# A change to a kernel

A Trainium2 kernel in raw Bass. Each change is traced through the code before it is run; then its result is given, and at the end why.

## The inputs

From the reference program:

~~~python
D_MODEL = 1024
BATCH = 1
SEQ = 1024
DEPTH = 2
GRID_W = 64
CTX_LEN = 256
HEAD_DIM = 64
A_HEADS = (3 * D_MODEL) // (8 * HEAD_DIM)
A_WIDTH = A_HEADS * HEAD_DIM
B_WIDTH = D_MODEL // 4
HYENA_ORDER = 2
C_HEADS = (3 * D_MODEL) // (8 * HEAD_DIM)
C_KV_HEADS = 2
C_WIDTH = C_HEADS * HEAD_DIM
C_KV_WIDTH = C_KV_HEADS * HEAD_DIM
MIX_WIDTH = A_WIDTH + B_WIDTH + C_WIDTH
SPLIT_SIZES = (A_WIDTH, A_WIDTH, A_WIDTH, A_WIDTH, (HYENA_ORDER + 1) * B_WIDTH, B_WIDTH, C_WIDTH, C_KV_WIDTH, C_KV_WIDTH, C_WIDTH)
IN_WIDTH = 4 * A_WIDTH + (HYENA_ORDER + 2) * B_WIDTH + 2 * C_WIDTH + 2 * C_KV_WIDTH
NA_KH = 8
NA_KW = 16
WINDOW = 128
C_BLOCK = 128
ROPE_BASE = 10000.0
HY_EMB = 33
HY_BANDS = (HY_EMB - 1) // 2
HY_FILTER_WIDTH = 64
HY_SHORT = 3
HY_FAST_DECAY = 0.3
HY_SLOW_DECAY = 1.5
HY_TARGET = 1e-2
RMS_EPS = 1e-6
NEG_INF = -1e30
kernel_name = 'hybrid_natten_hyena_swa_prefix_block'
_drawn_inputs = setup_inputs
def setup_inputs(seed: int = 0) -> dict:
    key = jax.random.key(seed)
    ks = jax.random.split(key, 22)
    f32 = jnp.float32
    def nrm(k, shape, s):
        return s * jax.random.normal(k, shape, f32)
    return {
        'x': nrm(ks[0], (BATCH, SEQ, D_MODEL), 1.0),
        'c': nrm(ks[1], (BATCH, D_MODEL), 1.0),
        'ctx': nrm(ks[2], (BATCH, CTX_LEN, D_MODEL), 1.0),
        'c_ctx': nrm(ks[3], (D_MODEL,), 1.0),
        'norm_g': 1.0 + nrm(ks[4], (DEPTH, D_MODEL), 0.02),
        'w_ada': nrm(ks[5], (DEPTH, D_MODEL, 3 * D_MODEL), 0.5 * D_MODEL ** -0.5),
        'b_ada': nrm(ks[6], (DEPTH, 3 * D_MODEL), 0.01),
        'w_in': nrm(ks[7], (DEPTH, D_MODEL, IN_WIDTH), D_MODEL ** -0.5),
        'w_out': nrm(ks[8], (DEPTH, MIX_WIDTH, D_MODEL), MIX_WIDTH ** -0.5),
        'na_rpb': nrm(ks[9], (DEPTH, A_HEADS, 2 * NA_KH - 1, 2 * NA_KW - 1), 0.1),
        'hy_conv_w': nrm(ks[10], (DEPTH, HY_SHORT, (HYENA_ORDER + 1) * B_WIDTH), HY_SHORT ** -0.5),
        'hy_conv_b': nrm(ks[11], (DEPTH, (HYENA_ORDER + 1) * B_WIDTH), 0.01),
        'hy_w1': nrm(ks[12], (DEPTH, HY_EMB, HY_FILTER_WIDTH), 1.0),
        'hy_b1': nrm(ks[13], (DEPTH, HY_FILTER_WIDTH), 0.1),
        'hy_freq1': 1.0 + nrm(ks[14], (DEPTH, HY_FILTER_WIDTH), 0.01),
        'hy_w2': nrm(ks[15], (DEPTH, HY_FILTER_WIDTH, HY_FILTER_WIDTH), HY_FILTER_WIDTH ** -0.5),
        'hy_b2': nrm(ks[16], (DEPTH, HY_FILTER_WIDTH), 0.1),
        'hy_freq2': 1.0 + nrm(ks[17], (DEPTH, HY_FILTER_WIDTH), 0.01),
        'hy_w3': nrm(ks[18], (DEPTH, HY_FILTER_WIDTH, 2 * HYENA_ORDER * B_WIDTH), HY_FILTER_WIDTH ** -0.5),
        'hy_d': nrm(ks[19], (DEPTH, HYENA_ORDER, B_WIDTH), 0.3),
        'sink': nrm(ks[20], (DEPTH, C_HEADS), 1.0),
        'final_g': 1.0 + nrm(ks[21], (D_MODEL,), 0.02),
    }
def setup_inputs(seed=0):
    import zlib
    import numpy as np
    out = dict(_drawn_inputs(seed))
    spreads = {}
    factors = {'ctx': 3.101,
     'norm_g': 4.897,
     'b_ada': 3.219,
     'na_rpb': 53.8,
     'hy_conv_b': 5.076,
     'hy_freq1': 2.859,
     'hy_freq2': 8.0,
     'sink': 8.0,
     'final_g': 7.619}
    for name, (base, spread) in spreads.items():
        noise = np.random.default_rng([zlib.crc32(name.encode()), seed]).standard_normal(out[name].shape)
        drawn = base * np.exp(spread * noise) if base else spread * noise
        out[name] = jnp.asarray(drawn.astype(out[name].dtype))
    for name, factor in factors.items():
        out[name] = (out[name] * factor).astype(out[name].dtype)
    return out
~~~

## The kernel

This version passes the check below. Parts that the changes do not touch are left out, as marked.

~~~python
import math
from contextlib import ExitStack
import numpy as np
import concourse.bass as bass
from concourse import mybir
F32 = mybir.dt.float32
ALU = mybir.AluOpType
ACT = mybir.ActivationFunctionType
P = 128
D = 1024
KC = D // P
SEQ, CTX = 1024, 256
TOK = SEQ + CTX
NT, NTC = SEQ // P, CTX // P
DEPTH = 2
GRID = 64
CH = 256
HD = 64
QSCALE = HD ** -0.5
EPS = 1e-6
NEG = -1e30
# ... lines 22 to 33 stand in the diff
NS_MAIN, NS_CTX = 9, 3
DFT_START = [0, 2, 4, 7, 10, 13, 16, 19, 22]
N_DFT = 25
SQ5, C1, S1 = math.sqrt(0.5), math.cos(math.pi / 8), math.sin(math.pi / 8)
TWO_PI_A, TWO_PI_B = 6.28125, 0.0019340515136718750
# ... lines 39 to 51 left out
def rope_tables():
    pos = np.arange(SEQ)
    row, col = pos // GRID, pos % GRID
# ... lines 55 to 62 left out
def attention_masks():
# ... lines 64 to 68 left out
    rows = np.zeros((P, 10, GRID), np.float32)
# ... lines 70 to 77 left out
def filter_tables(L):
# ... lines 79 to 88 left out
    late = dec[back]
    late[0] = 0.0
    both = np.concatenate([dec, late], 0).reshape(2 * L // P, P, CH)
    return feats, both.transpose(1, 0, 2).astype(np.float32)
def build(nc, A):
    ctx = ExitStack()
    with ctx:
        def sb(name, shape):
            return ctx.enter_context(nc.sbuf_tensor(name, shape, F32))
        act_t = sb("act_t", [P, KC, TOK])
        mix = sb("mix", [P, KC, TOK])
        ring = sb("ring", [P, RING, KC, P])
        R_SIZE = 26000
        region = sb("region", [P, R_SIZE])
        ident = sb("ident", [P, P])
        ones = sb("ones", [P, P])
        condT = sb("condT", [P, KC, 2])
        silu_c = sb("silu_c", [P, KC, 2])
        norm_g = sb("norm_g", [P, DEPTH + 1, KC])
        b_ada = sb("b_ada", [P, DEPTH, N_ADA])
        ada = sb("ada", [P, DEPTH, N_ADA, 2])
# ... lines 110 to 113 left out
        ps = ctx.enter_context(nc.psum_tensor("ps", [P, 8, 512], F32))
        def view(start, *shape):
            n = int(np.prod(shape))
            assert start + n <= R_SIZE, (start, shape)
            v = region[:, start:start + n]
            if len(shape) == 2:
                v = v.rearrange("p (a b) -> p a b", b=shape[1])
# ... lines 121 to 127 stand in the diff
        decay = view(4608, 2 * NT, CH)
        z_tm = view(9216, NT + NTC, CH)
        x1_tm = view(11776, NT + NTC, CH)
        dft_f = view(14336, N_DFT, P)
        dft_i = view(17536, N_DFT, P)
        PAD = TOK + 4
# ... lines 134 to 163 left out
        g_in = view(15616, 2, TOK)
        x_in = view(0, 2, TOK)
        fin = view(2560, 2, SEQ)
        def sem(name):
            return ctx.enter_context(nc.semaphore(name))
# ... lines 169 to 175 stand in the diff
        sq_ready = [sem(f"sq_ready{l}") for l in range(DEPTH + 1)]
        sq_used = [sem(f"sq_used{l}") for l in range(DEPTH + 1)]
        ms_ready, std_ready = sem("ms_ready"), sem("std_ready")
        ada_ready, scaled, h_ready = sem("ada_ready"), per_layer("scaled"), per_layer("h_ready")
        pads_set, dft_in, pc_ready, conv_ready = sem("pads_set"), per_layer("dft_in"), per_layer("pc_ready"), per_layer("conv_ready")
# ... lines 181 to 187 left out
        yt_ready, yt_mm, yt_taken, hyena_done = (per_layer(x) for x in ("yt_ready", "yt_mm", "yt_taken", "hyena_done"))
        v_mm, v_taken, rope_in, rope_done = (per_layer(x) for x in ("v_mm", "v_taken", "rope_in", "rope_done"))
        masks_in, traw_in, qst_zero = per_layer("masks_in"), per_layer("traw_in"), sem("qst_zero")
        qst_ready, s_ready, neg_ready, p_ready = sem("qst_ready"), sem("s_ready"), sem("neg_ready"), sem("p_ready")
        es_ready, pt_ready, pt_dve, pt_act = sem("es_ready"), sem("pt_ready"), sem("pt_dve"), sem("pt_act")
        o_ready, on_ready, ot_ready, ot_taken = sem("o_ready"), sem("on_ready"), sem("ot_ready"), sem("ot_taken")
        unit_step = sem("unit_step")
        g_mm, g_taken, mix_gated = (per_layer(x) for x in ("g_mm", "g_taken", "mix_gated"))
        g_stored = [[sem(f"g_stored{l}_{b}") for b in range(2)] for l in L2]
        g_in_in = [[sem(f"g_in_in{l}_{b}") for b in range(2)] for l in L2]
        xin_in = [[sem(f"xin_in{l}_{b}") for b in range(2)] for l in L2]
        x_stored, fin_ready = sem("x_stored"), sem("fin_ready")
        fin_out = [sem(f"fin_out{b}") for b in range(2)]
        vec_step = sem("vec_step")
# ... lines 202 to 204 left out
        class Steps:
            def __init__(self, eng):
                self.eng, self.open, self.at = eng, {}, {}
            def __call__(self, ins, sem=None):
                s = vec_step if sem is None else sem
                self.at[s.name] = self.at.get(s.name, 0) + 1
                ins.then_inc(s, 1)
                self.open[s.name] = (s, self.at[s.name])
            def join(self):
                for s, n in self.open.values():
                    self.eng.wait_ge(s, n)
# ... lines 216 to 221 stand in the diff
        def taken_before(l, stage):
            return l * TAKEN + dict(pb=0, q=N_PB, k=N_PB + N_Q, out=TAKEN - N_OUT, end=TAKEN)[stage]
        def gate_parts(l):
            return [(b, t, w) for b in range(N_G) for t, w in groups(ntok(l))]
        def done_at(l, stage):
            return STREAM_AT[l, stage]
# ... lines 228 to 250 left out
        before, counted = {}, [0, 0, 0]
# ... lines 252 to 258 left out
        def chunks(sec, ji):
            _, first, n = sec[4][ji]
            return [(i * P, NT + i) for i in range(NTC)] + [(CTX + i * P, first + i) for i in range(n)]
        block = ctx.enter_context(nc.Block())
        @block.sync
# ... lines 264 to 270 stand in the diff
                                 A["weights"][bass.ds(i * RING + s, 1)].rearrange("a p f -> (a p) f")
                                 ).then_inc(slot_in[s], 16)
# ... lines 273 to 284 stand in the diff
                for b in range(2):
                    g.memset(pc_in[:, b, 0:1], 0.0).then_inc(pads_set, 1)
                    g.memset(pc_in[:, b, SEQ + 1:SEQ + 3], 0.0).then_inc(pads_set, 1)
                    g.memset(pc_in[:, b, PAD - 1:PAD], 0.0).then_inc(pads_set, 1)
                pool.dma_start(dft_f, A["dft_f"]).then_inc(dft_in[l], 16)
                pool.dma_start(dft_i, A["dft_i"]).then_inc(dft_in[l], 16)
                pool.wait_ge(conv_ready[l], N_PB)
                pool.wait_ge(tp_ready[l], 4 * len(time_tiles(l)))
                pool.dma_start(w3f, A["w3"][l, 0]).then_inc(fl_in[l], 16)
                pool.dma_start(w3r, A["w3"][l, 1]).then_inc(fl_in[l], 16)
                pool.dma_start(w12, A["w12"][l]).then_inc(fl_in[l], 16)
                conv_n = x_n = 0
                for ji, (isctx, o, ns, nt) in enumerate(jobs(l)):
                    nm = "_ctx" if isctx else ""
                    if o == 0:
                        if isctx:
                            pool.wait_ge(yt_ready[l], 1)
                        pool.dma_start(feats[0:66, 0:nt * P], A["feats" + nm]).then_inc(fl_in[l], 16)
                    if ji:
                        pool.wait_ge(x_taken[l], x_n)
                    pool.dma_start(decay[:, 0:2 * nt], A["decay" + nm]).then_inc(dec_in[l], 16)
                    pool.dma_start(d_row[0:1], A["hy_d"][l, o:o + 1]).then_inc(drow_in[l], 16)
# ... lines 307 to 315 left out
                pool.wait_ge(hyena_done[l], 1)
                pool.dma_start(rope_cs, A["rope"]).then_inc(rope_in[l], 16)
# ... lines 318 to 335 left out
                pool.wait_ge(mix_gated[l], 1)
                for m in range(KC):
                    if m >= 2:
                        pool.wait_ge(block_taken, taken_before(l, "out") + m - 1)
                    pool.dma_start(x_in[:, m % 2], A["x_mid" if l else "x_blocks"][m]).then_inc(xin_in[l][m % 2], 16)
                    if l == 0 and m >= 1:
                        pool.wait_ge(block_taken, taken_before(l, "out") + m)
                        pool.dma_start(A["x_mid"][m - 1], act_t[:, m - 1]).then_inc(x_stored, 16)
                if l == 0:
                    pool.wait_ge(block_taken, taken_before(l, "end"))
                    pool.dma_start(A["x_mid"][KC - 1], act_t[:, KC - 1]).then_inc(x_stored, 16)
            for m in range(KC):
                pool.wait_ge(fin_ready, m + 1)
                pool.dma_start(A["out"][m], fin[:, m % 2]).then_inc(fin_out[m % 2], 16)
# ... lines 350 to 352 left out
        def _(pe):
            mm, tr = nc.tensor.matmul, nc.tensor.transpose
            at = [0]
            def over_blocks(n, emit):
                done = 0
                while done < n:
                    turns, base = (n - done) // RING, at[0] // RING
                    if at[0] % RING == 0 and turns >= 2:
                        with pe.Fori(0, turns) as i:
                            for s in range(RING):
                                pe.wait_ge(slot_in[s], (i + (base + 1)) * 16)
                                emit(i * RING + (done + s), s)
                        done += turns * RING
                        at[0] += turns * RING
                    else:
                        s = at[0] % RING
                        pe.wait_ge(slot_in[s], 16 * (base + 1))
# ... lines 370 to 391 stand in the diff
                    mm(out[:, 0:CH], mats[:, m0], spec[:, slot, 0], start=True, stop=True)
                    return mm(out[:, CH:], mats[:, m0 + 1], spec[:, slot, 0], start=True, stop=True)
                if slot < 2:
                    mm(out[:, 0:CH], mats[:, m0], spec[:, slot, 0], start=True, stop=False)
                    return mm(out[:, 0:CH], mats[:, m0 + 1], spec[:, slot, 1], start=False, stop=True)
                plus, minus = (m0 + 2, m0 + 1) if inverse else (m0 + 1, m0 + 2)
                mm(out, mats[:, m0], spec[:, slot].rearrange("p a c -> p (a c)"), start=True, stop=False,
                   skip_group_check=True)
                mm(out[:, 0:CH], mats[:, plus], spec[:, slot, 1], start=False, stop=False, skip_group_check=True)
                return mm(out[:, CH:], mats[:, minus], spec[:, slot, 0], start=False, stop=True, skip_group_check=True)
            def hyena(l, fill):
                net = taps = bf = xn = wn = 0
                for ji, (isctx, o, ns, nt) in enumerate(jobs(l)):
                    if o == 0:
                        pe.wait_ge(fl_in[l], 16 * (4 + isctx))
                        pe.wait_ge(block_taken, taken_before(l, "q"))
                        for gi, (t, w) in enumerate(groups(nt * P)):
                            last = mm(ps[:, gi, 0:w], w12[0:66, 0], feats[0:66, t:t + w], start=True, stop=True)
                        last.then_inc(mlp_mm[l], 1)
                        pe.wait_ge(hid_ready[l], net + 1)
                        for gi, (t, w) in enumerate(groups(nt * P)):
                            last = mm(ps[:, 2 + gi, 0:w], w12[:, 1], mlp[2][:, t:t + w], start=True, stop=True)
                        last.then_inc(mlp_mm[l], 1)
# ... lines 415 to 418 left out
                    for i in range(nt):
                        if taps >= 2:
                            pe.wait_ge(tap_ready[l], taps - 1)
                        for e in range(2):
                            t = 2 * i + e
                            last = mm(ps[:, 4 + taps % 2, e * CH:(e + 1) * CH], hid[:, (t % nt) * P:(t % nt + 1) * P],
# ... lines 425 to 454 left out
                    if o == 1:
                        pe.wait_ge(yt_ready[l], 1 + isctx)
                        for gi, (b, t0, w) in enumerate(back_tiles(isctx)):
                            if gi >= 2 or isctx:
                                pe.wait_ge(yt_taken[l], 4 * isctx + gi - 1 if gi >= 2 else 4)
                            for e in range(w):
                                last = tr(ps[:, 4 + gi % 2, e * P:(e + 1) * P], z_tm[:, t0 + e, b * P:(b + 1) * P], ident[:])
                            last.then_inc(yt_mm[l], 1)
            def attention(l, sec):
                name, _, kb, vcol, tiles = sec
                base, _, _ = before[l, name]
                nu = 2 * len(tiles)
                with pe.Fori(0, 3) as pr:
# ... lines 468 to 472 left out
                    def scores(k):
                        ji, par = divmod(k, 2)
                        _, first, n = tiles[ji]
# ... lines 476 to 479 left out
                        bank, q = 2 * (k % 2), q_st[:, ji % 2, par]
# ... lines 481 to 486 left out
                    def transpose_p(k):
# ... lines 488 to 493 left out
                        for c, (col, _) in enumerate(cs):
                            bank, at_col = (4, c) if c < half else (5, c - half)
                            last = tr(ps[:, bank, at_col * P:(at_col + 1) * P], p_sb[:, k % 2, col:col + P], ident[:])
                        last.then_inc(pt_ready, 1)
                    def times_v(k):
# ... lines 499 to 504 left out
                        for c, (_, t) in enumerate(cs):
                            v = v_tm[:, t, bass.ds(pr * P + par * HD, HD)] if kb is None else \
                                v_tm[:, t, vcol + par * HD:vcol + (par + 1) * HD]
                            last = mm(ps[:, 6 + ji % 2, par * HD:(par + 1) * HD], pt_sb[:, k % 2, c * P:(c + 1) * P], v,
                                      start=(c == 0), stop=(c == len(cs) - 1))
                        last.then_inc(o_ready, 1)
                    def half_of(_):
                        return pr * (nu // 2) + base // 2
                    def transpose_o(w):
                        pe.wait_ge(on_ready, u0 + (2 * w + 2))
                        tr(ps[:, 6 + w % 2, P:2 * P], o_sb[:, w % 2], ident[:]).then_inc(ot_ready, 1)
                    scores(0)
                    scores(1)
                    for k in range(nu):
                        transpose_p(k)
                        if k + 2 < nu:
                            scores(k + 2)
                        times_v(k)
# ... lines 523 to 533 stand in the diff
                    for _ in range(min(n, len(parts) - done[0])):
                        c = done[0]
                        b, t, w = parts[c]
                        s = at[0] % RING
                        if t == 0:
                            pe.wait_ge(slot_in[s], 16 * (at[0] // RING + 1))
                        if c >= 2:
                            pe.wait_ge(g_taken[l], c - 1)
                        for k in range(KC):
                            last = mm(ps[:, 6 + c % 2, 0:w], ring[:, s, k], act_t[:, k, t:t + w],
                                      start=(k == 0), stop=(k == KC - 1))
                        done[0] += 1
                        if t + w == ntok(l):
                            last.then_inc(block_done, 1)
                            at[0] += 1
# ... lines 549 to 564 stand in the diff
                    for gi, (t0, w) in enumerate(time_tiles(l)):
                        c = b * len(time_tiles(l)) + gi
                        if c >= 2:
                            pe.wait_ge(tp_taken[l], c - 1)
                        for t in range(t0, t0 + w):
                            col = 1 + t * P + (2 if t >= NT else 0)
                            last = tr(ps[:, 6 + c % 2, (t - t0) * P:(t - t0 + 1) * P], pc_out[:, b % 2, col:col + P], ident[:])
                        last.then_inc(tp_ready[l], 1)
                emit = project(act_t, n, taken_before(l, "pb"))
                def pb_block(idx, s):
                    emit(idx, s)
                    if 1 <= idx <= 4:
                        to_time(idx - 1)
                for b in range(N_PB):
                    s = at[0] % RING
                    pe.wait_ge(slot_in[s], 16 * (at[0] // RING + 1))
                    pb_block(b, s)
                    at[0] += 1
                pe.wait_ge(tp_taken[l], 4 * len(time_tiles(l)))
# ... lines 584 to 602 stand in the diff
                    for k in range(KC):
                        w = ring[:, slots[k // 2]].rearrange("p k m -> p (k m)")[:, (k % 2) * 512:(k % 2) * 512 + 512]
                        last = mm(ps[:, 6 + t % 2], act_t[:, k, t * P:(t + 1) * P], w, start=(k == 0), stop=(k == KC - 1))
                        if t == NT + NTC - 1 and k % 2:
                            last.then_inc(block_done, 1)
                    if t < NT + NTC - 1:
                        last.then_inc(v_mm[l], 1)
                at[0] += N_V
                pe.wait_ge(v_taken[l], NT + NTC)
                pe.wait_ge(rope_done[l], 1)
# ... lines 613 to 634 stand in the diff
                nu = 2 * len(tiles)
                with act.Fori(0, 3) as pr:
                    u0 = pr * nu + base
                    def exps(k):
                        n = CTX + tiles[k // 2][2] * P
# ... lines 640 to 647 left out
                    def take_pt(k):
# ... lines 649 to 653 left out
                        fn(pt_sb[:, k % 2, half * P:cs * P], ps[:, 5, 0:(cs - half) * P], ACT.Copy).then_inc(pt_act, 1)
# ... lines 655 to 659 left out
            def gate_filler(l):
                parts, done = gate_parts(l), [0]
                def fill(n):
                    for _ in range(min(n, len(parts) - done[0])):
                        c = done[0]
                        b, t, w = parts[c]
                        if t + w == ntok(l):
                            act.wait_ge(block_done, done_at(l, "g") + b + 1)
# ... lines 668 to 671 left out
                        elif l:
                            act.wait_ge(g_stored[0][c], 16 * (len(gate_parts(0)) // 2))
                        fn(g_st[:, c % 2, 0:w], ps[:, 6 + c % 2, 0:w], ACT.Silu).then_inc(g_taken[l], 1)
                        act.wait_ge(g_taken[l], c + 1)
                        if l and c == 0:
                            act.wait_ge(mix_gated[0], N_G)
# ... lines 678 to 692 stand in the diff
                        fn(act_t[:, k, t0:t1], act_t[:, k, t0:t1], ACT.Identity,
                           bias=ada[:, l, k, c:c + 1]).then_inc(h_ready[l], 1)
                act.wait_ge(pads_set, 6 * (l + 1))
                def pad_block(b):
                    act.wait_ge(block_done, done_at(l, "pb") + b + 1)
                    if b >= 2:
                        act.wait_ge(conv_ready[l], b - 1)
                    src = ps[:, 3 * (b % 2):3 * (b % 2) + 3].rearrange("p a b -> p (a b)")
                    fn(pc_in[:, b % 2, 1:1 + SEQ], src[:, 0:SEQ], ACT.Copy).then_inc(pc_ready[l], 1)
                    if l == 0:
                        fn(pc_in[:, b % 2, SEQ + 3:SEQ + 3 + CTX], src[:, SEQ:TOK], ACT.Copy).then_inc(pc_ready[l], 1)
                def take_tiles(b):
                    dst = z_tm if b < 2 else x1_tm
# ... lines 706 to 717 left out
                for ji, (isctx, o, ns, nt) in enumerate(jobs(l)):
                    at_taps, at_signal, at_slot, at_end = fills(l, isctx)
                    if o == 0:
                        for layer in range(2):
                            act.wait_ge(arg_ready[l], net + 1)
                            dst = mlp[2] if layer == 0 else hid
                            fn(dst[:, 0:nt * P], mlp[0][:, 0:nt * P], ACT.Sin).then_inc(hid_ready[l], 1)
                            net += 1
                    for i in range(nt):
# ... lines 727 to 729 left out
                        fn(sq_t(i), room[:, 2 * i:2 * i + 2].rearrange("p a b -> p (a b)"), ACT.Square).then_inc(tsq_ready[l], 1)
                    taps += nt
                    act.wait_ge(en_ready[l], ji + 1)
                    fn(k_rt, k_rt, ACT.Sqrt).then_inc(rt_ready[l], 1)
# ... lines 734 to 744 left out
                fill(len(gate_parts(l)))
                for t in range(NT + NTC):
                    if t < NT + NTC - 1:
                        act.wait_ge(v_mm[l], t + 1)
                    else:
                        act.wait_ge(block_done, done_at(l, "v") + N_V)
# ... lines 751 to 757 stand in the diff
            v = nc.vector
            step = Steps(dve)
            def tt(out, a, op, b, sem=None):
                step(v.tensor_tensor(out, a, b, op), sem)
            def stt(out, a, c, op, b, sem=None):
                step(v.scalar_tensor_tensor(out=out, in0=a, scalar=c, in1=b, op0=ALU.mult, op1=op), sem)
            def mul(out, a, c, sem=None):
# ... lines 765 to 775 stand in the diff
                a, k = mlp[0][:, 0:n], mlp[1][:, 0:n]
                step(v.tensor_scalar(a, src, b, f, add, mult))
                step.join()
                step(v.tensor_scalar(k, a, 1.0 / (2 * math.pi), ROUND, mult, add))
# ... lines 780 to 894 left out
            def hyena(l):
# ... lines 896 to 898 left out
                for ji, (isctx, o, ns, nt) in enumerate(jobs(l)):
# ... lines 900 to 981 left out
                    else:
                        step(v.memset(stat_h[:, 0:1], 0.0), yt_ready[l])
                        for gi, (b, t0, w) in enumerate(back_tiles(isctx)):
                            dve.wait_ge(yt_mm[l], back_n + 1)
                            dst = mix[:, b, t0 * P:(t0 + w) * P]
                            tt(dst, dst, mult, ps[:, 4 + gi % 2, 0:w * P], yt_taken[l])
                            back_n += 1
# ... lines 989 to 998 stand in the diff
                for blk in [mix[:, MIX_C + i, 0:SEQ] for i in range(3)] + [k_fm[:, N_K - 1, 0:SEQ]]:
                    step(v.stream_shuffle(rope_t[:, 0], blk, [i ^ 16 for i in range(32)]))
                    step.join()
                    tt(rope_t[:, 1], rope_t[:, 0], mult, rope_cs[:, 1])
                    tt(blk, blk, mult, rope_cs[:, 0])
# ... lines 1004 to 1008 left out
            def attention(l, sec):
                name, qb, kb, _, tiles = sec
                base, sinks, steps = before[l, name]
# ... lines 1012 to 1014 left out
                per = steps_of(name, nu)
                with dve.Fori(0, 3) as pr:
# ... lines 1017 to 1022 left out
                    def join():
                        dve.wait_ge(unit_step, pr * per + (steps + own[0]))
                    def q_block(j):
                        return mix[:, bass.ds(pr + qb, 1), j * P:(j + 1) * P].rearrange("p a b -> p (a b)")
                    def stage_q(w):
# ... lines 1028 to 1030 left out
                        for par in range(2):
                            src = mix[64 * par:64 * par + 64, bass.ds(pr + qb, 1), j * P:(j + 1) * P]
                            v.tensor_scalar(q_st[64 * par:64 * par + 64, w % 2, par], src.rearrange("p a b -> p (a b)"),
                                            QSCALE, None, mult).then_inc(qst_ready, 1)
                    def softmax_in(k):
                        j, first, n = tiles[k // 2]
# ... lines 1037 to 1042 left out
                        bank = 2 * (k % 2)
# ... lines 1044 to 1047 left out
                        if n:
# ... lines 1049 to 1053 left out
                            src = ps[:, bank:bank + 2].rearrange("p a b -> p (a b)")[:, 0:n * P]
# ... lines 1055 to 1067 left out
                    def divide(w):
# ... lines 1069 to 1080 left out
                        for par in range(2):
                            v.tensor_scalar(o_sb[:, w % 2, par * HD:(par + 1) * HD], ps[:, 6 + w % 2, par * HD:(par + 1) * HD],
                                            stat[:, 18 + par:19 + par], None, mult).then_inc(on_ready, 1)
                    def take_o(w):
                        dve.wait_ge(ot_ready, w0 + (w + 1))
                        v.tensor_scalar(q_block(tiles[w][0]), ps[:, 6 + w % 2, P:2 * P], 1.0, None, mult).then_inc(ot_taken, 1)
# ... lines 1087 to 1106 left out
                            take_o(k // 2 - 1)
                    divide(nw - 1)
                    take_o(nw - 1)
                    assert own[0] == per, (name, own[0], per)
            bf = None
# ... lines 1112 to 1119 stand in the diff
                if l:
                    dve.wait_ge(x_stored, 16 * KC)
                for k in range(KC):
                    for c, (t0, t1) in enumerate(((0, SEQ), (SEQ, TOK))):
                        stt(act_t[:, k, t0:t1], act_t[:, k, t0:t1], mod_a[:, k, c:c + 1], mult, rstd[:, t0:t1], scaled[l])
# ... lines 1125 to 1127 left out
                for b in range(N_PB):
# ... lines 1129 to 1137 left out
                    if b < 4:
                        stt(y[:, 1:1 + w], x[:, 2:2 + w], cw[2], add, y[:, 1:1 + w], conv_ready[l])
                    else:
                        if l == 0:
                            stt(mix[:, b - 4, SEQ:TOK], x[:, SEQ + 4:SEQ + 4 + CTX], cw[2], add, y[:, SEQ + 3:SEQ + 3 + CTX])
# ... lines 1143 to 1157 stand in the diff
                dve.wait_ge(traw_in[l], 16 * 12)
                dve.wait_ge(qst_zero, l + 1)
                for sec in sections(l):
                    attention(l, sec)
                for m in range(N_G):
# ... lines 1163 to 1165 left out
                for m in range(KC):
                    dve.wait_ge(block_done, done_at(l, "out") + m + 1)
                    dve.wait_ge(xin_in[l][m % 2], 16 * (m // 2 + 1))
                    src = ps[:, 3 * (m % 2):3 * (m % 2) + 3].rearrange("p a b -> p (a b)")
                    if l == 0:
                        stt(act_t[:, m, SEQ:TOK], src[:, SEQ:TOK], ada[:, l, 2 * KC + m, 1:2], add, x_in[:, m % 2, SEQ:TOK])
                    v.scalar_tensor_tensor(out=act_t[:, m, 0:SEQ], in0=src[:, 0:SEQ], scalar=ada[:, l, 2 * KC + m, 0:1],
                                           in1=x_in[:, m % 2, 0:SEQ], op0=mult, op1=add).then_inc(block_taken, 1)
# ... lines 1174 to 1179 left out
def lay_out(i):
    f = np.float32
    i = {k: np.asarray(v, f) for k, v in i.items()}
    o = {}
    blocks = lambda w, cols: [w[:, c].reshape(KC, P, P).transpose(1, 0, 2).reshape(P, KC * P) for c in cols]
    rng = lambda a, n: [np.arange(a + P * b, a + P * b + P) for b in range(n)]
    heads = lambda a: [np.concatenate([np.arange(a + HD * h, a + HD * h + HD) for h in C_HEAD_ORDER[p:p + 2]])
# ... lines 1187 to 1204 stand in the diff
    o["x_blocks"] = x.reshape(KC, P, TOK)
    o["cond"] = np.stack([col(i["c"][0], KC), col(i["c_ctx"], KC)], 2)
    o["norm_g"] = np.stack([col(i["norm_g"][l], KC) for l in range(DEPTH)] + [col(i["final_g"], KC)], 1)
    o["b_ada"] = np.stack([col(i["b_ada"][l], N_ADA) for l in range(DEPTH)], 1)
    o["conv_w"] = np.stack([np.stack([col(i["hy_conv_w"][l, t], 6) for t in range(3)] + [col(i["hy_conv_b"][l], 6)], 2)
                            for l in range(DEPTH)], 1)
# ... lines 1211 to 1246 left out
~~~

## The check

Each version is built for the chip and then run in the instruction-level simulator with its race detector on. The run must end, and the outputs must be finite and agree with the reference within bounds. A version can fail by a data race, a semaphore race, a deadlock, NaN or inf, wrong values, a read of memory that it has not written, or a refusal by the build. The simulator fills memory that was never written with NaN and refuses most reads of bytes that still belong to an earlier tile.

## Change 1, to the kernel above

~~~diff
--- before.py
+++ after.py
@@ -22,12 +22,22 @@
 LOWEST = -3.0e38
 N_ADA, N_PB, N_Q, N_K, N_V, N_G, N_OUT = 24, 6, 6, 4, 4, 8, 8
 RING = 4
-STREAM = [(0, "ada", N_ADA), (0, "pb", N_PB), (0, "g", N_G), (1, "ada", N_ADA), (0, "q", N_Q), (0, "k", N_K),
-          (0, "v", N_V), (0, "out", N_OUT), (1, "pb", N_PB), (1, "g", N_G), (1, "q", N_Q), (1, "k", N_K),
-          (1, "v", N_V), (1, "out", N_OUT)]
-N_STREAM = sum(n for _, _, n in STREAM)
-STREAM_AT = {(l, name): sum(n for _, _, n in STREAM[:i]) for i, (l, name, n) in enumerate(STREAM)}
-assert N_STREAM % RING == 0 and all(a % 2 == 0 for a in STREAM_AT.values())
+N_EARLY = 2 * KC
+LATE = [(0, "ada", b) for b in range(N_EARLY, N_ADA)] + [(1, "ada", b) for b in range(N_ADA)]
+LATE_PER = RING - 1
+N_LATE_FIRST = len(LATE) - LATE_PER * (N_Q + N_K)
+def stream():
+    stage = lambda l, name, n: [(l, name, b) for b in range(n)]
+    out = stage(0, "ada", N_EARLY) + stage(0, "pb", N_PB) + stage(0, "g", N_G) + LATE[:N_LATE_FIRST]
+    for i, block in enumerate(stage(0, "q", N_Q) + stage(0, "k", N_K)):
+        out += [block] + LATE[N_LATE_FIRST + LATE_PER * i:N_LATE_FIRST + LATE_PER * (i + 1)]
+    out += stage(0, "v", N_V) + stage(0, "out", N_OUT)
+    for name, n in (("pb", N_PB), ("g", N_G), ("q", N_Q), ("k", N_K), ("v", N_V), ("out", N_OUT)):
+        out += stage(1, name, n)
+    return out
+STREAM = stream()
+STREAM_AT = {(l, name): STREAM.index((l, name, 0)) for l, name, _ in STREAM if (l, name, 0) in STREAM}
+assert len(STREAM) % RING == 0 and all(a % 2 == 0 for (_, n), a in STREAM_AT.items() if n != "ada") and STREAM_AT[0, "q"] % RING == 0
 MIX_B, MIX_A, MIX_C = 0, 2, 5
 C_HEAD_ORDER = (0, 3, 1, 4, 2, 5)
 SLOT_R = (0, 8, 4, 2, 6, 1, 3, 7, 5)
@@ -121,7 +131,7 @@
             if len(shape) == 3:
                 v = v.rearrange("p (a b c) -> p a b c", b=shape[1], c=shape[2])
             return v
-        sq = view(0, 3, 512)
+        sq = view(12288, 3, 512)
         rstd = view(1536, TOK)
         spec = view(0, NS_MAIN, 2, CH)
         khat = view(4608, NS_MAIN, 2, CH)
@@ -169,7 +179,8 @@
         L2 = range(DEPTH)
         def per_layer(name):
             return [sem(f"{name}{l}") for l in L2]
-        consts_in, consts_set, x_loaded, silu_ready = sem("consts_in"), sem("consts_set"), sem("x_loaded"), sem("silu_ready")
+        consts_in, consts_set, cond_in, silu_ready = sem("consts_in"), sem("consts_set"), sem("cond_in"), sem("silu_ready")
+        x_loaded = [sem(f"x_loaded{k}") for k in range(KC)]
         slot_in = [sem(f"slot_in{s}") for s in range(RING)]
         block_done = sem("block_done")
         block_taken = sem("block_taken")
@@ -216,6 +227,11 @@
                 self.open = {}
         def ntok(l):
             return TOK if l == 0 else SEQ
+        def norm_parts(n):
+            return [(0, SEQ), (SEQ, TOK)][:1 if n == SEQ else 2]
+        def norm_order(n):
+            parts = [(k, t, 512, 6 + t // 512) for k in range(KC) for t in range(0, SEQ, 512)]
+            return parts + [(k, SEQ, CTX, 2) for k in range(KC) if n > SEQ]
         def groups(n):
             return [(t, min(512, n - t)) for t in range(0, n, 512)]
         TAKEN = N_PB + N_Q + N_K + N_OUT
@@ -264,7 +280,7 @@
         def _(sp):
             for s in range(RING):
                 sp.dma_start(ring[:, s].rearrange("p k m -> p (k m)"), A["weights"][s]).then_inc(slot_in[s], 16)
-            with sp.Fori(1, N_STREAM // RING) as i:
+            with sp.Fori(1, len(STREAM) // RING) as i:
                 for s in range(RING):
                     sp.wait_ge(block_done, i * RING + (s + 1 - RING))
                     sp.dma_start(ring[:, s].rearrange("p k m -> p (k m)"),
@@ -273,12 +289,13 @@
         @block.gpsimd
         def _(pool):
             g = nc.gpsimd
-            for dst, src in ((ident[:], A["ident"]), (condT[:], A["cond"]), (norm_g[:], A["norm_g"]),
+            g.memset(ones[:], 1.0).then_inc(consts_set, 1)
+            for k in range(KC):
+                pool.dma_start(act_t[:, k], A["x_blocks"][k]).then_inc(x_loaded[k], 16)
+            for dst, src in ((ident[:], A["ident"]), (norm_g[:], A["norm_g"]),
                              (b_ada[:], A["b_ada"]), (conv_w[:], A["conv_w"]), (f_small[:], A["f_small"]),
                              (sink[:], A["sink"])):
                 pool.dma_start(dst, src).then_inc(consts_in, 16)
-            pool.dma_start(act_t[:], A["x_blocks"].rearrange("m p t -> p m t")).then_inc(x_loaded, 16)
-            g.memset(ones[:], 1.0).then_inc(consts_set, 1)
             for l in L2:
                 if l:
                     pool.wait_ge(block_taken, taken_before(l, "pb"))
@@ -370,22 +387,24 @@
                         emit(done, s)
                         done += 1
                         at[0] += 1
-            def project(src, n, first_taken):
-                def emit(idx, s):
+            def project(src, n, first_taken, src_ready=None):
+                def emit(idx, s, parity=None):
+                    parity = s % 2 if parity is None else parity
                     if first_taken or not isinstance(idx, int) or idx >= 2:
                         pe.wait_ge(block_taken, idx + (first_taken - 1))
                     for k in range(KC):
+                        if src_ready is not None and isinstance(idx, int) and idx == 0:
+                            pe.wait_ge(src_ready, k + 1)
                         for gi, (t, w) in enumerate(groups(n)):
-                            last = mm(ps[:, 3 * (s % 2) + gi, 0:w], ring[:, s, k], src[:, k, t:t + w],
+                            last = mm(ps[:, 3 * parity + gi, 0:w], ring[:, s, k], src[:, k, t:t + w],
                                       start=(k == 0), stop=(k == KC - 1))
                     last.then_inc(block_done, 1)
                 return emit
-            def sum_of_squares(l, n):
-                for gi, (t, w) in enumerate(groups(n)):
-                    for k in range(KC):
-                        pe.wait_ge(sq_ready[l], gi * KC + k + 1)
-                        mm(ps[:, gi, 0:w], ones[:], sq[:, (gi * KC + k) % 3, 0:w],
-                           start=(k == 0), stop=(k == KC - 1)).then_inc(sq_used[l], 1)
+            def sum_of_squares(l, n, first, count):
+                for i, (k, t, w, bank) in list(enumerate(norm_order(n)))[first:first + count]:
+                    pe.wait_ge(sq_ready[l], i + 1)
+                    mm(ps[:, bank, 0:w], ones[:], sq[:, i % 3, 0:w],
+                       start=(k == 0), stop=(k == KC - 1)).then_inc(sq_used[l], 1)
             def transform(mats, slot, bank, inverse):
                 m0, out = DFT_START[slot], ps[:, bank]
                 if slot < 2 and not inverse:
@@ -523,11 +542,25 @@
                         if k >= 2 and k % 2 == 0:
                             transpose_o(k // 2 - 1)
                     transpose_o(nu // 2 - 1)
-            def ada_block(idx, s):
-                out = ps[:, 7, bass.ds(idx * 2, 2)] if not isinstance(idx, int) else ps[:, 7, 2 * idx:2 * idx + 2]
-                for k in range(KC):
-                    last = mm(out, ring[:, s, k], silu_c[:, k], start=(k == 0), stop=(k == KC - 1))
-                last.then_inc(block_done, 1)
+            def ada_block(bank):
+                def emit(idx, s):
+                    out = ps[:, bank, 2 * idx:2 * idx + 2] if isinstance(idx, int) else ps[:, bank, bass.ds(idx * 2, 2)]
+                    for k in range(KC):
+                        last = mm(out, ring[:, s, k], silu_c[:, k], start=(k == 0), stop=(k == KC - 1))
+                    last.then_inc(block_done, 1)
+                return emit
+            def with_late(first, count, emit):
+                base = at[0] // RING
+                with pe.Fori(0, count // 2) as i:
+                    for e in range(2):
+                        for s in range(RING):
+                            pe.wait_ge(slot_in[s], (i * 2 + (base + e + 1)) * 16)
+                            if s == 0:
+                                emit(i * 2 + e, s, e)
+                            else:
+                                late(i * (2 * LATE_PER) + (N_LATE_FIRST + LATE_PER * (first + e) + s - 1), s)
+                at[0] += count * RING
+            late = ada_block(7)
             def gate_filler(l):
                 parts, done = gate_parts(l), [0]
                 def fill(n):
@@ -549,16 +582,17 @@
                         else:
                             last.then_inc(g_mm[l], 1)
                 return fill
-            pe.wait_ge(consts_in, 16 * 7)
+            pe.wait_ge(consts_in, 16 * 6)
             pe.wait_ge(consts_set, 1)
             pe.wait_ge(silu_ready, 1)
+            early = ada_block(5)
             for l in L2:
                 n = ntok(l)
-                if l:
-                    pe.wait_ge(block_taken, taken_before(l, "pb"))
-                else:
-                    over_blocks(N_ADA, ada_block)
-                sum_of_squares(l, TOK)
+                if l == 0:
+                    for k in range(KC):
+                        over_blocks(N_EARLY // KC, lambda idx, s, k=k: early(k * (N_EARLY // KC) + idx, s))
+                        sum_of_squares(l, TOK, 2 * k, 2)
+                    sum_of_squares(l, TOK, 2 * KC, KC)
                 pe.wait_ge(h_ready[l], 2 * KC)
                 def to_time(b):
                     pe.wait_ge(conv_ready[l], b + 1)
@@ -584,19 +618,21 @@
                 fill = gate_filler(l)
                 hyena(l, fill)
                 fill(len(gate_parts(l)))
+                pe.wait_ge(g_taken[l], len(gate_parts(l)))
                 if l == 0:
-                    pe.wait_ge(g_taken[l], len(gate_parts(l)))
-                    over_blocks(N_ADA, ada_block)
-                    v_banks_free = ada_ready, DEPTH
+                    over_blocks(N_LATE_FIRST, late)
+                pe.wait_ge(hyena_done[l], 1)
+                q_emit, k_emit = project(act_t, n, taken_before(l, "q")), project(act_t, TOK, taken_before(l, "k"))
+                if l == 0:
+                    with_late(0, N_Q, q_emit)
+                    with_late(N_Q, N_K, k_emit)
                 else:
-                    v_banks_free = g_taken[l], len(gate_parts(l))
-                pe.wait_ge(hyena_done[l], 1)
-                over_blocks(N_Q, project(act_t, n, taken_before(l, "q")))
-                over_blocks(N_K, project(act_t, TOK, taken_before(l, "k")))
+                    over_blocks(N_Q, q_emit)
+                    over_blocks(N_K, k_emit)
                 slots = [(at[0] + i) % RING for i in range(N_V)]
                 for i, s in enumerate(slots):
                     pe.wait_ge(slot_in[s], 16 * ((at[0] + i) // RING + 1))
-                pe.wait_ge(*v_banks_free)
+                pe.wait_ge(ada_ready, 3)
                 for t in range(NT + NTC):
                     if t >= 2:
                         pe.wait_ge(v_taken[l], t - 1)
@@ -613,22 +649,28 @@
                 pe.wait_ge(qst_zero, l + 1)
                 for sec in sections(l):
                     attention(l, sec)
-                pe.wait_ge(mix_gated[l], N_G)
-                over_blocks(N_OUT, project(mix, n, taken_before(l, "out")))
-            pe.wait_ge(block_taken, DEPTH * TAKEN)
-            sum_of_squares(DEPTH, SEQ)
+                emit = project(mix, n, taken_before(l, "out"), mix_gated[l])
+                for m in range(N_OUT):
+                    over_blocks(1, lambda _, s, m=m: emit(m, s))
+                    if m:
+                        sum_of_squares(l + 1, n, 2 * m - 2, 2)
+                pe.wait_ge(block_taken, taken_before(l, "end"))
+                sum_of_squares(l + 1, n, 2 * KC - 2, 2 + KC)
         @block.scalar
         def _(act):
             fn = nc.scalar.activation
             def squares(l, n):
-                for gi, (t, w) in enumerate(groups(n)):
-                    for k in range(KC):
-                        i = gi * KC + k
-                        if i >= 3:
-                            act.wait_ge(sq_used[l], i - 2)
-                        fn(sq[:, i % 3, 0:w], act_t[:, k, t:t + w], ACT.Square).then_inc(sq_ready[l], 1)
-                act.wait_ge(ms_ready, l + 1)
-                fn(rstd[:, 0:n], rstd[:, 0:n], ACT.Sqrt).then_inc(std_ready, 1)
+                for i, (k, t, w, _) in enumerate(norm_order(n)):
+                    if t == 0 and l == 0:
+                        act.wait_ge(x_loaded[k], 16)
+                    elif t == 0:
+                        act.wait_ge(block_taken, taken_before(l - 1, "out") + k + 1)
+                    if i >= 3:
+                        act.wait_ge(sq_used[l], i - 2)
+                    fn(sq[:, i % 3, 0:w], act_t[:, k, t:t + w], ACT.Square).then_inc(sq_ready[l], 1)
+                for c, (t0, t1) in enumerate(norm_parts(n)):
+                    act.wait_ge(ms_ready, 2 * l + c + 1)
+                    fn(rstd[:, t0:t1], rstd[:, t0:t1], ACT.Sqrt).then_inc(std_ready, 1)
             def attention(l, sec):
                 name, _, kb, _, tiles = sec
                 base, sinks, _ = before[l, name]
@@ -678,15 +720,14 @@
                         act.dma_start(A["gates"][b, :, t:t + w], g_st[:, c % 2, 0:w]).then_inc(g_stored[l][c % 2], 16)
                         done[0] += 1
                 return fill
-            act.wait_ge(consts_in, 16 * 7)
+            act.dma_start(condT[:], A["cond"]).then_inc(cond_in, 16)
+            act.wait_ge(cond_in, 16)
             fn(silu_c[:], condT[:], ACT.Silu).then_inc(silu_ready, 1)
-            act.wait_ge(x_loaded, 16)
+            act.wait_ge(consts_in, 16 * 6)
             for l in L2:
                 n = ntok(l)
-                if l:
-                    act.wait_ge(block_taken, taken_before(l, "pb"))
                 squares(l, TOK)
-                act.wait_ge(ada_ready, l + 1)
+                act.wait_ge(ada_ready, 3 if l else 1)
                 for k in range(KC):
                     for c, (t0, t1) in enumerate(((0, SEQ), (SEQ, TOK))):
                         act.wait_ge(scaled[l], 2 * k + c + 1)
@@ -751,7 +792,6 @@
                     fn(v_tm[:, t], ps[:, 6 + t % 2], ACT.Copy).then_inc(v_taken[l], 1)
                 for sec in sections(l):
                     attention(l, sec)
-            act.wait_ge(block_taken, DEPTH * TAKEN)
             squares(DEPTH, SEQ)
         @block.vector
         def _(dve):
@@ -765,11 +805,13 @@
                 step(v.tensor_scalar(out, a, c, None, ALU.mult), sem)
             add, sub, mult = ALU.add, ALU.subtract, ALU.mult
             def norm(l, n):
-                dve.wait_ge(sq_used[l], KC * len(groups(n)))
-                src = ps[:, 0:3].rearrange("p a b -> p (a b)")
-                step(v.tensor_scalar(rstd[:, 0:n], src[:, 0:n], 1.0 / D, EPS, mult, add), ms_ready)
-                dve.wait_ge(std_ready, l + 1)
-                step(v.reciprocal(rstd[:, 0:n], rstd[:, 0:n]))
+                dve.wait_ge(sq_used[l], len(norm_order(n)))
+                srcs = ps[:, 6:8].rearrange("p a b -> p (a b)"), ps[:, 2, 0:CTX]
+                for (t0, t1), src in zip(norm_parts(n), srcs):
+                    step(v.tensor_scalar(rstd[:, t0:t1], src, 1.0 / D, EPS, mult, add), ms_ready)
+                for c, (t0, t1) in enumerate(norm_parts(n)):
+                    dve.wait_ge(std_ready, 2 * l + c + 1)
+                    step(v.reciprocal(rstd[:, t0:t1], rstd[:, t0:t1]))
                 step.join()
             def reduce_arg(n, bank, b, f):
                 src = ps[:, bank:bank + 2].rearrange("p a b -> p (a b)")[:, 0:n]
@@ -989,10 +1031,11 @@
                 step.join()
                 step(v.memset(stat_h[:, 0:1], 0.0), hyena_done[l])
                 step.join()
-            def take_ada(l):
-                dve.wait_ge(block_done, done_at(l, "ada") + N_ADA)
-                tt(ada[:, l], ps[:, 7, 0:2 * N_ADA].rearrange("p (a b) -> p a b", b=2), add,
-                   b_ada[:, l].unsqueeze(2).broadcast_to([P, N_ADA, 2]), ada_ready)
+            def take_ada(l, first, bank, col, done):
+                dve.wait_ge(block_done, done)
+                n = min(N_ADA, first + (N_EARLY if bank == 5 else N_ADA)) - first
+                tt(ada[:, l, first:first + n], ps[:, bank, 2 * col:2 * (col + n)].rearrange("p (a b) -> p a b", b=2), add,
+                   b_ada[:, l, first:first + n].unsqueeze(2).broadcast_to([P, n, 2]), ada_ready)
                 step.join()
             def rope(l):
                 dve.wait_ge(rope_in[l], 16)
@@ -1112,8 +1155,8 @@
             for l in L2:
                 n = ntok(l)
                 if l == 0:
-                    dve.wait_ge(consts_in, 16 * 7)
-                    take_ada(0)
+                    dve.wait_ge(consts_in, 16 * 6)
+                    take_ada(0, 0, 5, 0, N_EARLY)
                 step(v.scalar_tensor_tensor(out=mod_a[:], in0=ada[:, l, KC:2 * KC], scalar=1.0,
                                             in1=norm_g[:, l].unsqueeze(2).broadcast_to([P, KC, 2]), op0=add, op1=mult))
                 norm(l, TOK)
@@ -1143,15 +1186,17 @@
                         stt(mix[:, b - 4, 0:SEQ], x[:, 2:2 + SEQ], cw[2], add, y[:, 1:1 + SEQ], conv_ready[l])
                     step.join()
                 hyena(l)
-                if l == 0:
-                    take_ada(1)
                 for dst, first, stage, count, width in ((mix, MIX_A, "q", N_Q, n), (k_fm, 0, "k", N_K, TOK)):
+                    apart = 1 if l else RING
                     with dve.Fori(0, count // 2) as i:
                         for e in range(2):
-                            dve.wait_ge(block_done, i * 2 + (done_at(l, stage) + e + 1))
+                            dve.wait_ge(block_done, i * (2 * apart) + (done_at(l, stage) + apart * e + 1))
                             src = ps[:, 3 * e:3 * e + 3].rearrange("p a b -> p (a b)")
                             v.tensor_scalar(dst[:, bass.ds(i * 2 + (first + e), 1), 0:width].rearrange("p a b -> p (a b)"),
                                             src[:, 0:width], 1.0, None, mult).then_inc(block_taken, 1)
+                if l == 0:
+                    take_ada(0, N_EARLY, 7, 0, STREAM_AT[0, "v"])
+                    take_ada(1, 0, 7, N_ADA - N_EARLY, STREAM_AT[0, "v"])
                 dve.wait_ge(block_taken, taken_before(l, "out"))
                 rope(l)
                 dve.wait_ge(masks_in[l], 16 * 3)
@@ -1187,18 +1232,16 @@
                        for p in (0, 2, 4)]
     per = []
     rows = np.concatenate(rng(384, 2) + rng(0, 3) + heads(640))
-    for l, name, _ in STREAM:
-        w = i["w_in"][l]
+    columns = {"ada": rng(0, N_ADA), "pb": rng(1536, 6), "q": rng(0, 3) + heads(2560), "k": rng(384, 3) + rng(2944, 1),
+               "g": rng(2304, 2) + rng(1152, 3) + heads(3200), "out": rng(0, 8)}
+    for l, name, b in STREAM:
         if name == "v":
+            w = i["w_in"][l]
             wv = np.concatenate([w[:, 768:1152], w[:, 3072:3200]], 1).reshape(KC, P, 512).transpose(1, 0, 2)
-            per += [wv[:, 2 * b:2 * b + 2].reshape(P, 1024) for b in range(N_V)]
-        elif name == "ada":
-            per += blocks(i["w_ada"][l], rng(0, N_ADA))
-        elif name == "out":
-            per += blocks(i["w_out"][l][rows], rng(0, 8))
+            per.append(wv[:, 2 * b:2 * b + 2].reshape(P, 1024))
         else:
-            per += blocks(w, {"pb": rng(1536, 6), "q": rng(0, 3) + heads(2560), "k": rng(384, 3) + rng(2944, 1),
-                              "g": rng(2304, 2) + rng(1152, 3) + heads(3200)}[name])
+            w = i["w_ada"][l] if name == "ada" else i["w_out"][l][rows] if name == "out" else i["w_in"][l]
+            per += blocks(w, [columns[name][b]])
     o["weights"] = np.stack(per)
     col = lambda a, n: a.reshape(n, P).T
     x = np.concatenate([i["x"][0], i["ctx"][0]], 0).T
~~~

### Trace

1. Hunks in diff order.
   - Stream: becomes a per-block list with late ada blocks interleaved among layer 0 q/k.
   - `sq`: moves from region 0 to 12288.
   - `x_loaded`: one semaphore per k; `cond_in` is new.
   - `norm_parts`/`norm_order`: sums go k by k into banks 6 and 7, the context part into bank 2.
   - SP: loop bound. Pool: reordered loads, six consts.
   - PE: `project` gains `parity` and `src_ready`; `sum_of_squares` is sliced; `ada_block(bank)` uses 5 or 7; `with_late` is new; g_taken and ada_ready waits change; out blocks mix with next-layer sums.
   - ACT: `squares` waits per k and does Sqrt per part; it loads condT.
   - DVE: `norm` in parts; `take_ada` called three times; q/k waits stride by `apart`.
   - `lay_out`: one block per stream entry.

2. Stream arithmetic. LATE has 8+24=32 entries, and N_LATE_FIRST=32-3*10=2. Layer 0 positions: ada 0-15, pb 16, g 22, late 30-31, q 32, k 56, v 72, out 76. Layer 1: pb 84, g 90, q 98, k 104, v 108, out 112, end 120. 120 and 32 divide by 4. The starts other than ada are even, and (1,"ada") at 41 is excluded by `n != "ada"`. The assertion holds. `lay_out` appends one block per entry in the same order, "v" included.

3. Do the ring waits in `with_late` match? For q, at[0]=32 and base=8. Trip i=0,e=0 waits 16*9 on each slot, and position 32 is turn 8, so the count is right. Trip i=2,e=1 waits 16*(4+8+2)=16*14 for position 52, turn 13. The k call has base 14 for position 56. The late index at first=0,i=0,e=0,s=1 is 2, and at the last (first=6,i=1,e=1,s=3) it is 6+2+21+2=31. All 32 are covered once, in stream order. Columns end at 64, inside bank 7.

4. Do DVE waits find the right q and k blocks? `i * (2 * apart) + (done_at + apart * e + 1)` gives 33, 37, 41 up to 53 for q; position 52 finishes at count 53. k gives 57 to 69, and position 68 finishes at 69. PE parity is e, and DVE reads banks `3*e`. The wait `idx + (first_taken - 1)` at idx 2 is block_taken>=7, which is q0 taken, before parity 0 is rewritten. With s always 0, the default `s % 2` would have collapsed both to one half, but `parity=e` is passed.

5. Bank 7 in layer 0. The late blocks start after `pe.wait_ge(g_taken[l], len(gate_parts(l)))`, so gate reads of banks 6 and 7 are complete. q/k touch banks 0-5 only. `take_ada` waits block_done 72, after the last late block at 71. Its two calls read columns 0:16 (n=8) and 16:64 (n=24). v writes banks 6/7 only after ada_ready 3. Each late group opens and closes in sequence; by the Trainium skill's PSUM page a start clears bits over the bank but leaves data, so earlier finished columns survive.

6. Could the ada split leave bytes unwritten? The first call covers columns 0-15: shift 0-7 and scale 8-15. `mod_a` reads KC:2*KC and ACT's bias reads k<8, both covered, with ada_ready 1. Gate entries 16-23 are read in the out stage, after the second call and its join. Layer 1 waits ada_ready>=3. All values of `ada` are written before reading.

7. First norm. Early blocks write bank 5, columns up to 32. `over_blocks(2, ...)` has turns=0, so indices are Python integers 0..15. PE then does two sums; ACT has issued Square in the same `norm_order`, waiting x_loaded[k]. At i=3 ACT waits sq_used 1, releasing slot 0; at i=23 it waits 21. PE waits sq_ready i+1. No cycle. DVE reads bank 5 once block_done is 16, while PE writes only 6, 7 and 2. pb block 1 rewrites bank 5 after h_ready, which follows `take_ada` in DVE order and its join.

8. Norm parts. `ps[:, 6:8]` flattens to 1024 columns for rstd 0:1024, and `ps[:, 2, 0:CTX]` fills 1024:1280. ms_ready reaches 2 per full norm, so layer 1 waits 3 and 4 and the final norm waits 5. Each part passes DVE, ACT Sqrt, DVE reciprocal through its own count. No count can be met early, since each engine goes in order c=0, 1.

9. Overlapped norm in the out stage. Out block m uses banks 0-2 or 3-5; sums use 6 and 7, where groups stay open in separate banks. After m, parts 2m-2 and 2m-1 are summed, that is k=m-1. ACT waits `taken_before(l-1,"out") + k + 1`, the increment attached to the DVE write of act_t chunk k. PE issues out block m before waiting on those squares, and out block m=2 needs only block 0 taken, so no cycle. Context sums use bank 2 after block_taken end, so DVE has left it. The slice [14:24] gives 10 parts with n=1280 and 2 parts with n=1024, matching `squares(1,TOK)` and `squares(DEPTH,SEQ)`.

10. Is the context half of act_t ready? DVE issues its context write before the counted main write of the same chunk, on a strict FIFO queue. The context squares come after the wait for count out+8. The x_mid store of the whole chunk leans on the same DVE order. The Trainium skill warns that the DRAIN after each DVE op does not make a same-engine dependent read safe. Here, though, the reader is another engine waiting on the later instruction's completion, and the DVE pipeline is in order. A small residue of doubt stays.

11. Does the moved `sq` (12288-13823) clash? In the out stage x_in is 0-2559, g_in 15616-18175 and fin 2560-4607: disjoint. The old place would have met x_in. dft_f begins at 14336. pc_in's address is left out, but pads and z/x1 tiles are live together, so x1_tm's range 11776-14335 should not hold it. Attention buffers may lie there; the first square waits for out block 0, which follows all eight mix gates, hence DVE's finished attention. rstd 1536-2815 overlaps x_in and is written only after all sq_used, hence after the last x_in read.

12. The early `src_ready` wait. Chunk k of mix is read after mix_gated k+1. Gate columns are ordered B(2), A(3), C(3), and mix is B 0, A 2, C 5, so gate m fits chunk m. The gating lines are left out. Blocks 1 to 7 follow all eight waits in PE order. Banks 6 and 7 were last read by attention's `take_o`, which precedes the gates on DVE.

13. Start-up. Consts are six DMAs, and every wait is 16*6. condT is loaded and awaited on ACT's side before Silu. Ones is memset before PE's consts_set wait. Each x chunk has its own semaphore, so no partial counts mix. Layer 1's v no longer waits g_taken directly, but the earlier added wait covers it. ACT reaches its final `fill` without needing q, so that wait cannot block.

14. Forecast: no fault was found. The riskiest new access is ACT squaring act_t chunk by chunk into moved `sq` during the out stage. It is closed by `act.wait_ge(block_taken, taken_before(l - 1, "out") + k + 1)` and by the disjoint region ranges. What remains open is the unseen gating and buffer lines. A pass is expected.

Verdict before the run: it passes the check (chance of passing: 87 in 100).

### Result

The version passed the check.

## Why change 1 passed

A near version failed with a data race:

~~~text
PsumBankConflict: PSUM bank conflict (core 0): DVE READ(ps) and the earlier PE WRITE(ps) both use PSUM bank 2, partitions 0-31, and nothing orders them: the earlier instruction is PE instruction #2936 and engine DVE is only synchronized with PE instructions through #2933.
Prior Instruction I-3284 :  PE Matmult wait:S[sq_ready1]>=6 out=[dt.float32@ps_set+1280:[[4096, 128], [1, 256]]] in=[dt.float32@region_set+13312:[[26000, 128], [1, 256]], dt.float32@ones_set:[[128, 128], [1, 128]]] start_tensor_calc=False stop_tensor_calc=False tile_size=(128, 128) tile_position=(0, 0)  update:S[sq_used1]++1
[cut]
~~~

From that version to this one (the hunks that bear on the fault; 2 others are left out):

~~~diff
--- before.py
+++ after.py
@@ -230,4 +230,7 @@
         def norm_parts(n):
             return [(0, SEQ), (SEQ, TOK)][:1 if n == SEQ else 2]
+        def norm_order(n):
+            parts = [(k, t, 512, 6 + t // 512) for k in range(KC) for t in range(0, SEQ, 512)]
+            return parts + [(k, SEQ, CTX, 2) for k in range(KC) if n > SEQ]
         def groups(n):
             return [(t, min(512, n - t)) for t in range(0, n, 512)]
@@ -398,10 +401,9 @@
                     last.then_inc(block_done, 1)
                 return emit
-            def sum_of_squares(l, n, k):
-                for gi, (t, w) in enumerate(groups(n)):
-                    i = k * len(groups(n)) + gi
+            def sum_of_squares(l, n, first, count):
+                for i, (k, t, w, bank) in list(enumerate(norm_order(n)))[first:first + count]:
                     pe.wait_ge(sq_ready[l], i + 1)
-                    mm(ps[:, 6 + gi, 0:w] if gi < 2 else ps[:, 2, CTX:CTX + w], ones[:], sq[:, i % 3, 0:w],
-                       start=(k == 0), stop=(k == KC - 1), skip_group_check=True).then_inc(sq_used[l], 1)
+                    mm(ps[:, bank, 0:w], ones[:], sq[:, i % 3, 0:w],
+                       start=(k == 0), stop=(k == KC - 1)).then_inc(sq_used[l], 1)
             def transform(mats, slot, bank, inverse):
                 m0, out = DFT_START[slot], ps[:, bank]
@@ -651,21 +654,19 @@
                     over_blocks(1, lambda _, s, m=m: emit(m, s))
                     if m:
-                        sum_of_squares(l + 1, n, m - 1)
-                sum_of_squares(l + 1, n, KC - 1)
+                        sum_of_squares(l + 1, n, 2 * m - 2, 2)
+                pe.wait_ge(block_taken, taken_before(l, "end"))
+                sum_of_squares(l + 1, n, 2 * KC - 2, 2 + KC)
         @block.scalar
         def _(act):
             fn = nc.scalar.activation
             def squares(l, n):
-                ng = len(groups(n))
-                for k in range(KC):
-                    if l == 0:
+                for i, (k, t, w, _) in enumerate(norm_order(n)):
+                    if t == 0 and l == 0:
                         act.wait_ge(x_loaded[k], 16)
-                    else:
+                    elif t == 0:
                         act.wait_ge(block_taken, taken_before(l - 1, "out") + k + 1)
-                    for gi, (t, w) in enumerate(groups(n)):
-                        i = k * ng + gi
-                        if i >= 3:
-                            act.wait_ge(sq_used[l], i - 2)
-                        fn(sq[:, i % 3, 0:w], act_t[:, k, t:t + w], ACT.Square).then_inc(sq_ready[l], 1)
+                    if i >= 3:
+                        act.wait_ge(sq_used[l], i - 2)
+                    fn(sq[:, i % 3, 0:w], act_t[:, k, t:t + w], ACT.Square).then_inc(sq_ready[l], 1)
                 for c, (t0, t1) in enumerate(norm_parts(n)):
                     act.wait_ge(ms_ready, 2 * l + c + 1)
~~~

The likeliest break was the context sum in bank 2. Even out blocks write banks 0-2, and DVE reads the context from bank 2 with `src[:,SEQ:TOK]`. In this version `norm_order` places all eight context parts last, and in layer 0's out stage PE issues them only after `pe.wait_ge(block_taken, taken_before(l, "end"))`. DVE's context read precedes the counted instruction of the same block, so every read of bank 2 is past.

The near version summed context inside the loop, in `ps[:, 2, CTX:CTX + w]`. Its message gives `sq_ready1>=6` and an output at 1280 = 2*512+256: i=5, so k=1, the third sum after out block m=2. DVE had synchronised through PE #2933, likely that block's last matmul; #2936 is three instructions on. The conflicting DVE read is likely block 2's context read. Disjoint columns do not help: the PSUM skill page forbids two engines on one bank and quadrant, and the message applies that rule.

The same interleaving held a second hazard (inferred from the code, not in the message): out block 2's `start` would clear the written bits of the open context sum in bank 2, so its next part would overwrite. Here no such group is open then.

The trace in hindsight. The forecast was right. Step 9 decided it: "Context sums use bank 2 after block_taken end, so DVE has left it", the wait whose absence the near run exposes, though the step did not say that same-bank column splitting would fail. Step 11's "should not hold it" about pc_in is a guess, since its address is left out, and step 12 rests on unseen gating lines. The pass settles both for the simulator, along with step 10's residue over the context half of act_t; it settles nothing about the chip.

To carry over. When a reduction is moved to overlap a stage that fills and drains PSUM, check each accumulator's bank against that stage's reads as well as its writes, by bank and quadrant rather than by column, and find the wait that separates them.
